# A change to a kernel

A Trainium2 kernel in Tile for eight cores. Each change is traced through the code before it is run; then its result is given, and at the end why.

## The inputs

From the reference program:

~~~python
D_MODEL = 1024
BATCH = 1
SEQ = 1024
DEPTH = 1
CHUNK = 64
HEAD_DIM = 64
D_A = 384
HEADS_A = D_A // HEAD_DIM
D_B = 256
HEADS_B = D_B // HEAD_DIM
D_C = 384
HEADS_C = D_C // HEAD_DIM
D_MIX = D_A + D_B + D_C
IN_COLS = 2 * D_A + 3 * D_B + 2 * D_C
CONV_A_WIDTH = 31
CONV_B_WIDTH = 3
SG_BLOCK = 128
PEER_HEADS = 8
D_KEY = 256
N_KEYS = 128
N_EXPERTS = N_KEYS * N_KEYS
TOPK = 16
PEER_BLOCK = 128
PLE_DIM = 256
EPS = 1e-6
kernel_name = "hybrid_conv_sgmlp_peer_trunk"
_drawn_inputs = setup_float32
def setup_float32(seed: int = 0) -> dict:
    key = jax.random.key(0)
    ks = jax.random.split(key, 24)
    L, D = DEPTH, D_MODEL
    nrm = lambda k, shp, sc: jax.random.normal(k, shp, jnp.float32) * sc
    gain = lambda k, shp: 1.0 + 0.05 * jax.random.normal(k, shp, jnp.float32)
    return {
        "x": nrm(ks[0], (BATCH, SEQ, D), 1.0),
        "p": nrm(ks[1], (DEPTH, BATCH, SEQ, PLE_DIM), 1.0),
        "g_mix": gain(ks[2], (L, D)),
        "w_in": nrm(ks[3], (L, D, IN_COLS), D ** -0.5),
        "conv_a_w": nrm(ks[4], (L, CONV_A_WIDTH, D_A), CONV_A_WIDTH ** -0.5),
        "conv_a_b": nrm(ks[5], (L, D_A), 0.02),
        "ln_a_g": gain(ks[6], (L, D_A)),
        "ln_a_b": nrm(ks[7], (L, D_A), 0.02),
        "conv_b_w": nrm(ks[8], (L, CONV_B_WIDTH, D_B), CONV_B_WIDTH ** -0.5),
        "ln_c_g": gain(ks[9], (L, D_C)),
        "ln_c_b": nrm(ks[10], (L, D_C), 0.02),
        "w_s": nrm(ks[11], (L, HEADS_C, SG_BLOCK, SG_BLOCK), 0.5 * SG_BLOCK ** -0.5),
        "b_s": gain(ks[12], (L, HEADS_C, SG_BLOCK)),
        "w_out": nrm(ks[13], (L, D_MIX, D), D_MIX ** -0.5),
        "g_ffn": gain(ks[14], (L, D)),
        "w_q": nrm(ks[15], (L, D, PEER_HEADS * D_KEY), D ** -0.5),
        "sub_keys": nrm(ks[16], (L, PEER_HEADS, 2, N_KEYS, D_KEY // 2), (D_KEY // 2) ** -0.5),
        "expert_u": nrm(ks[17], (L, N_EXPERTS, D), D ** -0.5),
        "expert_v": nrm(ks[18], (L, N_EXPERTS, D), 0.1),
        "g_ple": gain(ks[19], (L, D)),
        "w_pe": nrm(ks[20], (L, PLE_DIM, D), PLE_DIM ** -0.5),
        "w_pg": nrm(ks[21], (L, D, D), D ** -0.5),
        "g_final": gain(ks[22], (D,)),
    }
def setup_float32(seed=0):
    import zlib
    import numpy as np
    out = dict(_drawn_inputs(seed))
    spreads = {}
    factors = {'conv_a_b': 4.803,
     'ln_a_g': 3.258,
     'ln_a_b': 8.0,
     'ln_c_g': 5.779,
     'ln_c_b': 23.134,
     'b_s': 2.678,
     'g_ffn': 6.657,
     'g_ple': 38.203}
    for name, (base, spread) in spreads.items():
        noise = np.random.default_rng([zlib.crc32(name.encode()), seed]).standard_normal(out[name].shape)
        drawn = base * np.exp(spread * noise) if base else spread * noise
        out[name] = __import__('jax').numpy.asarray(drawn.astype(out[name].dtype))
    for name, factor in factors.items():
        out[name] = (out[name] * factor).astype(out[name].dtype)
    return out
def setup_inputs():
    return {k: jnp.asarray(v).astype(jnp.bfloat16) for k, v in setup_float32(0).items()}
~~~

## The kernel

This version passes the check below.

~~~python
import concourse.bass as bass
from concourse import mybir
F32 = mybir.dt.float32
BF16 = mybir.dt.bfloat16
I32 = mybir.dt.int32
ACT = mybir.ActivationFunctionType
ALU = mybir.AluOpType
AX = mybir.AxisListType
EPS = 1e-6
ET = mybir.EngineType
GROUPS = [list(range(8))]
def input_shard_spec():
    ax = ("core_a", "core_b", "hbm")
    return {
        "p": (None, None, ax, None),
        "expert_u": (None, ax, None),
        "expert_v": (None, ax, None),
    }
SEGS = [(0, 1, 16), (1, 1, 8), (2, 1, 5), (3, 1, 4), (4, 1, 3), (5, 3, 2), (8, 8, 1)]
NCAND = sum(a * b for _, a, b in SEGS)
def kernel(tc, ins, outs):
    nc = tc.nc
    V, S, G, T, Y = nc.vector, nc.scalar, nc.gpsimd, nc.tensor, nc.sync
    out = outs[0]
    pid = Y.partition_id()
    vpid = V.partition_id()
    with (
        tc.sbuf_pool(name="big", bufs=1) as big,
        tc.sbuf_pool(name="cst", bufs=1) as cst,
        tc.sbuf_pool(name="wk", bufs=2) as wk,
        tc.psum_pool(name="pmm", bufs=4) as pmm,
        tc.psum_pool(name="ptp", bufs=2) as ptp,
        tc.psum_pool(name="pg", bufs=2) as pg,
        tc.manual_schedule(engines={ET.PE, ET.Activation, ET.DVE, ET.SP}),
    ):
        B_IN, B_OUT, B_TMP, B_U, B_V, B_N, B_G = 0, 36864, 53248, 69632, 102400, 135168, 151552
        off = {"t": B_TMP, "v": B_V}
        lim = {"t": B_TMP + 16384, "v": B_V + 32768}
        off["g"], lim["g"] = B_G, B_G + 16384
        def tmp(shape, dt_, name, where="t"):
            n = 4 if dt_ in (F32, I32) else 2
            for d in shape[1:]:
                n *= d
            n = (n + 31) // 32 * 32
            o = off[where]
            off[where] = o + n
            assert off[where] <= lim[where], name
            return big.tile(shape, dt_, name=name, offset=o)
        wr = tmp([8, 12, 4, 32], BF16, "wr", "v")
        V.memset(wr[:].rearrange("a g j c -> a (g j c)"), 0.0)
        mhalf = cst.tile([128, 8], F32, name="mhalf")
        V.memset(mhalf[:], -0.5)
        first = cst.tile([128, 1], BF16, name="first")
        S.activation(first[:], mhalf[:, 0:1], ACT.Square)
        ident = cst.tile([128, 128], BF16, name="ident")
        G.memset(ident[:], 1.0)
        G.affine_select(out=ident[:], in_=ident[:], compare_op=ALU.is_equal, fill=0.0, base=0,
                        pattern=[[-1, 128]], channel_multiplier=1)
        m8 = cst.tile([32, 8], F32, name="m8")
        V.memset(m8[:], 1.0)
        V.memset(m8[:, 0:1], 0.0)
        ones1 = cst.tile([1, 128], BF16, name="ones1")
        V.memset(ones1[:], 1.0)
        warm = cst.tile([128, 512], BF16, name="warm")
        V.memset(warm[:], 0.0)
        def keep_warm(num, n=512):
            pw = ptp.tile([128, n], F32, name="tp")
            for _ in range(num):
                T.matmul(pw[:], lhsT=warm[:, 0:128], rhs=warm[:, 0:n], start=True, stop=True)
        keep_warm(12)
        xm = cst.tile([128, 1024], BF16, name="xm")
        xh = tmp([32, 1024], BF16, "xh")
        Y.dma_start(out=xm[:], in_=ins["x"][0, bass.ds(pid * 128, 128), :])
        Y.dma_start(
            out=xh[:],
            in_=ins["x"][0].rearrange("(c r) d -> c r d", r=32)[bass.ds((pid * 4 + 31) % 32, 1)].rearrange(
                "o r d -> (o r) d"
            ),
        )
        rowsA = tmp([8, 128], BF16, "rowsA")
        rowsB = tmp([20, 128], BF16, "rowsB")
        rowsC = tmp([16, 128], BF16, "rowsC")
        S.dma_start(out=rowsA[:], in_=ins["g_mix"][0].rearrange("(c f) -> c f", f=128))
        w_in = big.tile([128, 8, 2304], BF16, name="w_in", offset=B_IN)
        wsrc = ins["w_in"][0].rearrange("(k p) c -> p k c", p=128)
        cab = tmp([1, 384], BF16, "cab")
        bsrow = tmp([6, 128], BF16, "bsrow")
        lng = tmp([128, 384], BF16, "lng")
        lnb = tmp([128, 384], BF16, "lnb")
        ws_n = tmp([128, 6, 128], BF16, "ws_n")
        Y.dma_start(out=w_in[:, :, 0:384], in_=wsrc[:, :, 0:384])
        for j in range(4):
            nk = 8 if j < 3 else 7
            Y.dma_start(out=wr[0:nk, :, j, :], in_=ins["conv_a_w"][0][j : 31 : 4].rearrange("k (g c) -> k g c", c=32))
        Y.dma_start(out=w_in[:, :, 384:768], in_=wsrc[:, :, 384:768])
        Y.dma_start(out=cab[:], in_=ins["conv_a_b"][0:1, :])
        Y.dma_start(out=w_in[:, :, 1920:2304], in_=wsrc[:, :, 1920:2304])
        Y.dma_start(out=rowsB[0:6], in_=ins["conv_b_w"][0].rearrange("k (c f) -> (k c) f", f=128))
        Y.dma_start(out=rowsB[6:9], in_=ins["ln_a_g"][0].rearrange("(c f) -> c f", f=128))
        Y.dma_start(out=rowsB[9:12], in_=ins["ln_a_b"][0].rearrange("(c f) -> c f", f=128))
        Y.dma_start(out=rowsB[12:20], in_=ins["g_ffn"][0].rearrange("(c f) -> c f", f=128))
        Y.dma_start(out=ws_n[:], in_=ins["w_s"][0].rearrange("h i j -> (h i) j").rearrange("(p q) j -> p q j", q=6))
        Y.dma_start(out=w_in[:, :, 1536:1920], in_=wsrc[:, :, 1536:1920])
        Y.dma_start(out=bsrow[:], in_=ins["b_s"][0])
        Y.dma_start(out=lng[:], in_=ins["ln_c_g"][0].partition_broadcast(128))
        Y.dma_start(out=lnb[:], in_=ins["ln_c_b"][0].partition_broadcast(128))
        Y.dma_start(out=w_in[:, :, 1024:1536], in_=wsrc[:, :, 1024:1536])
        Y.dma_start(out=rowsC[0:8], in_=ins["g_ple"][0].rearrange("(c f) -> c f", f=128))
        Y.dma_start(out=rowsC[8:16], in_=ins["g_final"].rearrange("(c f) -> c f", f=128))
        Y.dma_start(out=w_in[:, :, 768:1024], in_=wsrc[:, :, 768:1024])
        w_out = big.tile([128, 8, 1024], BF16, name="w_out", offset=B_OUT)
        wosrc = ins["w_out"][0].rearrange("(k p) c -> p k c", p=128)
        for k0, k1 in ((5, 8), (3, 5), (0, 3)):
            Y.dma_start(out=w_out[:, k0:k1], in_=wosrc[:, k0:k1])
        usrc = ins["expert_u"][0].rearrange("(a b) d -> b a d", b=128)
        uns = []
        for a2 in range(5):
            un = wk.tile([128, 2, 1024], BF16, name="un", tag="st", bufs=5)
            uns.append(un)
            Y.dma_start(out=un[:], in_=usrc[:, 2 * a2 : 2 * a2 + 2, :])
        def rstd_of(ss, scale, eps, nm):
            shape = list(ss.shape)
            l = wk.tile(shape, F32, name="lnt_" + nm, bufs=1)
            V.tensor_scalar(l[:], ss, scale, eps, ALU.mult, ALU.add)
            r = wk.tile(shape, F32, name="rst_" + nm, bufs=1)
            G.tensor_tensor(r[:], l[:], mhalf[0 : shape[0], 0 : shape[1]], ALU.pow)
            return r
        sq = tmp([128, 1024], BF16, "sq")
        sqh = tmp([32, 1024], BF16, "sqh")
        ssx = wk.tile([128, 2, 2], F32, name="ssx")
        V.memset(ssx[:], 1.0)
        lo_, hi_ = slice(0, 512), slice(512, 1024)
        S.activation(sq[:, lo_], xm[:, lo_], ACT.Square, accum_out=ssx[:, 0, 0:1])
        S.activation(sqh[:, lo_], xh[:, lo_], ACT.Square, accum_out=ssx[0:32, 1, 0:1])
        V.scalar_tensor_tensor(sq[:, hi_], xm[:, hi_], 1.0, xm[:, hi_], ALU.mult, ALU.mult, accum_out=ssx[:, 0, 1:2])
        V.scalar_tensor_tensor(sqh[:, hi_], xh[:, hi_], 1.0, xh[:, hi_], ALU.mult, ALU.mult, accum_out=ssx[0:32, 1, 1:2])
        ssm = wk.tile([128, 2], F32, name="ssm")
        V.tensor_tensor(ssm[:], ssx[:, :, 0], ssx[:, :, 1], ALU.add)
        rmh = rstd_of(ssm[:], 1.0 / 1024, EPS, "m")
        rm, rh = rmh[:, 0:1], rmh[0:32, 1:2]
        tpA = ptp.tile([128, 8], BF16, name="tp")
        T.transpose(tpA[:], rowsA[:], ident[0:8, 0:8])
        keep_warm(5)
        colsA = cst.tile([128, 8], F32, name="colsA")
        V.tensor_copy(colsA[:], tpA[:])
        dgm = tmp([128, 128], BF16, "dgm")
        V.tensor_scalar(dgm[:], ident[:], rm, None, ALU.mult)
        rh2 = wk.tile([32, 1], F32, name="rh2")
        V.tensor_tensor(rh2[:], rh, m8[:, bass.ds(vpid, 1)], ALU.mult)
        dgh = tmp([32, 32], BF16, "dgh")
        V.tensor_scalar(dgh[:], ident[0:32, 0:32], rh2[:], None, ALU.mult)
        idr = cst.tile([128, 32], BF16, name="idr")
        for j in range(4):
            G.tensor_copy(idr[32 * j : 32 * j + 32, :], ident[32 * j : 32 * j + 32, 32 * j : 32 * j + 32])
        w4 = cst.tile([128, 12, 8], BF16, name="w4")
        colsB = cst.tile([128, 36], F32, name="colsB")
        lnh = cst.tile([128, 6], F32, name="lnh")
        hb = tmp([128, 1024], BF16, "hb")
        aT = tmp([128, 8, 160], BF16, "aT")
        tms = [pmm.tile([128, 4, 128], F32, name="mm") for _ in range(2)]
        for kk in range(8):
            T.matmul(tms[kk // 4][:, kk % 4, :], lhsT=xm[:, kk * 128 : (kk + 1) * 128], rhs=dgm[:], start=True, stop=True)
        th_ = pmm.tile([128, 8, 32], F32, name="mm")
        for k in range(8):
            T.matmul(th_[:, k, :], lhsT=xh[:, k * 128 : (k + 1) * 128], rhs=dgh[:], start=True, stop=True)
        keep_warm(3)
        V.tensor_tensor(aT[:, 0:4, 32:160], tms[0][:], colsA[:, 0:4].unsqueeze(2).to_broadcast([128, 4, 128]), ALU.mult)
        for k in range(4):
            S.mul(aT[:, 4 + k, 32:160], tms[1][:, k, :], colsA[:, 4 + k : 5 + k])
        V.tensor_tensor(aT[:, :, 0:32], th_[:], colsA[:, 0:8].unsqueeze(2).to_broadcast([128, 8, 32]), ALU.mult)
        dga = tmp([128, 12, 8, 32], BF16, "dga", "v")
        dgb = tmp([128, 6, 128], BF16, "dgb", "v")
        y4 = tmp([128, 12, 156], BF16, "y4", "v")
        def zT(tiles, n0, pool=pmm):
            ps = pool.tile([128, len(tiles), 160 - n0], F32, name="mm" if pool is pmm else "pgm")
            for i, m in enumerate(tiles):
                for k in range(8):
                    T.matmul(ps[:, i, :], lhsT=w_in[:, k, m * 128 : (m + 1) * 128], rhs=aT[:, k, n0:160],
                             start=(k == 0), stop=(k == 7))
            return ps
        yT = tmp([128, 8, 128], BF16, "yT", "v")
        off_ioi = off["g"]
        sg = tmp([128, 3, 160], F32, "sg", "g")
        ya = tmp([128, 3, 161], BF16, "ya", "v")
        G.memset(ya[:, :, 160:161], 0.0)
        pval = pmm.tile([128, 3, 160], F32, name="mm")
        pgate = pmm.tile([128, 3, 160], F32, name="mm")
        for c in range(3):
            for k in range(8):
                T.matmul(pval[:, c, :], lhsT=w_in[:, k, c * 128 : (c + 1) * 128], rhs=aT[:, k, :], start=(k == 0), stop=(k == 7))
        tw4 = ptp.tile([128, 12, 8], BF16, name="tp")
        for g in range(12):
            T.transpose(tw4[:, g, :], wr[:, g].rearrange("a j c -> a (j c)"), ident[0:8, 0:8])
        V.tensor_scalar(w4[:], tw4[:], 0.5, None, ALU.mult)
        def mkdga(c):
            V.tensor_tensor(dga[:, 4 * c : 4 * c + 4], w4[:, 4 * c : 4 * c + 4].unsqueeze(3).to_broadcast([128, 4, 8, 32]),
                            idr[:].unsqueeze(1).unsqueeze(1).to_broadcast([128, 4, 8, 32]), ALU.mult)
        mkdga(0)
        mkdga(1)
        for c in range(3):
            for k in range(8):
                T.matmul(pgate[:, c, :], lhsT=w_in[:, k, (3 + c) * 128 : (4 + c) * 128], rhs=aT[:, k, :], start=(k == 0), stop=(k == 7))
        for c in range(3):
            S.activation(sg[:, c, :], pgate[:, c, :], ACT.Tanh, scale=0.5)
            V.scalar_tensor_tensor(ya[:, c, 0:160], sg[:, c, :], 1.0, pval[:, c, :], ALU.add, ALU.mult)
        for i in range(16):
            q, j = i // 4, i % 4
            e = (V, S, V, G, V, S, V, V, G, V, S, V, V, G, V, V)[i]
            dst = y4[32 * j : 32 * j + 32].rearrange("p (c q) t -> p q c t", q=4)[:, q]
            src = ya[32 * q : 32 * q + 32, :, j + 2 : j + 158]
            if e is S:
                S.copy(dst, src)
            else:
                e.tensor_copy(dst, src)
        mkdga(2)
        pv = pmm.tile([128, 384], F32, name="mm")
        for k in range(8):
            T.matmul(pv[:], lhsT=aT[:, k, 32:160], rhs=w_in[:, k, 1920:2304], start=(k == 0), stop=(k == 7))
        sel = cst.tile([6, 3, 128], BF16, name="sel")
        G.memset(sel[:], 1.0)
        for ci in range(3):
            for cond in (0, 1):
                G.affine_select(
                    out=sel[:, ci, :], in_=sel[:, ci, :], compare_op=ALU.is_ge, fill=0.0,
                    base=128 * ci if cond == 0 else 63 - 128 * ci,
                    pattern=[[1, 128]] if cond == 0 else [[-1, 128]],
                    channel_multiplier=-64 if cond == 0 else 64,
                )
        na = tmp([128, 384], BF16, "na", "v")
        vn = tmp([128, 384], BF16, "vn", "v")
        za = tmp([128, 3, 128], F32, "za", "g")
        tha = tmp([128, 3, 128], F32, "tha", "g")
        def gn_stats(pt, nm, nh, inv=True):
            st = wk.tile([128, nh, 6], F32, name="st" + nm, bufs=1)
            mv = wk.tile([128, nh, 2], F32, name="mv" + nm, bufs=1)
            for q in range(nh):
                V.bn_stats(st[:, q, :], pt[:, q * 64 : (q + 1) * 64])
            for q in range(nh):
                V.bn_aggr(mv[:, q, :], st[:, q, :])
            return mv, rstd_of(mv[:, :, 1], 1.0, EPS, nm) if inv else None
        def gn_apply(pt, dst, mv, r, nh):
            for q in range(nh):
                V.tensor_scalar(dst[:, q * 64 : (q + 1) * 64], pt[:, q * 64 : (q + 1) * 64],
                                mv[:, q, 0:1], r[:, q : q + 1], ALU.subtract, ALU.mult)
        def conv_a(c, pool):
            pc = pool.tile([128, 128], F32, name="pgm" if pool is pg else "mm")
            T.matmul(pc[:], lhsT=ones1[:], rhs=cab[:, c * 128 : (c + 1) * 128], start=True, stop=False, skip_group_check=True)
            for q in range(4):
                for k in range(8):
                    T.matmul(pc[:, 32 * q : 32 * q + 32], lhsT=y4[:, 4 * c + q, 4 * k : 4 * k + 128],
                             rhs=dga[:, 4 * c + q, k, :], start=False, stop=(k == 7), skip_group_check=True)
            return pc
        def branch_a_end(c):
            ta = ptp.tile([128, 128], BF16, name="tp")
            T.transpose(ta[:], na[:, c * 128 : (c + 1) * 128], ident[:])
            S.activation(tha[:, c, :], ta[:], ACT.Tanh, scale=lnh[:, c : c + 1], bias=lnh[:, 3 + c : 4 + c])
            V.tensor_scalar(za[:, c, :], ta[:], lnh[:, c : c + 1], lnh[:, 3 + c : 4 + c], ALU.mult, ALU.add)
            V.scalar_tensor_tensor(yT[:, c, :], tha[:, c, :], 1.0, za[:, c, :], ALU.add, ALU.mult)
        pu = zT((12, 13, 14), 32)
        pc0 = conv_a(0, pg)
        wsT = tmp([128, 6, 128], BF16, "wsT", "v")
        tw = ptp.tile([128, 6, 128], BF16, name="tp")
        for q in range(6):
            T.transpose(tw[:, q, :], ws_n[:, q, :], ident[:])
        tpB = ptp.tile([128, 20], BF16, name="tp")
        T.transpose(tpB[:], rowsB[:], ident[0:20, 0:20])
        uTs = wk.tile([128, 3, 128], BF16, name="uTs", bufs=1)
        S.copy(uTs[:], pu[:])
        mv0, r0_ = gn_stats(pc0[:], "a0", 2)
        mvv, _ = gn_stats(pv[:], "v", 6, False)
        rv = rstd_of(mvv[:, :, 1], 1.0, EPS, "v")
        nmv = wk.tile([128, 6], F32, name="nmv", bufs=1)
        G.tensor_tensor(nmv[:], mvv[:, :, 0], rv[:], ALU.mult)
        G.tensor_scalar(nmv[:], nmv[:], -1.0, None, ALU.mult)
        pc1 = conv_a(1, pg)
        S.copy(wsT[:].rearrange("j h i -> j (h i)").rearrange("j (p q) -> j q p", q=6), tw[:])
        mv1, r1_ = gn_stats(pc1[:], "a1", 2)
        pc2 = conv_a(2, pmm)
        gn_apply(pc0[:], na[:, 0:128], mv0, r0_, 2)
        V.tensor_copy(colsB[:, 0:20], tpB[:])
        for i in range(6):
            V.tensor_scalar(dgb[:, i, :], ident[:], colsB[:, i : i + 1], None, ALU.mult)
        mv2, r2_ = gn_stats(pc2[:], "a2", 2)
        V.memset(wsT[64:128, :, 0:64], 0.0)
        V.tensor_scalar(lnh[:], colsB[:, 6:12], 0.5, None, ALU.mult)
        gn_apply(pc1[:], na[:, 128:256], mv1, r1_, 2)
        pcg = zT((8, 9), 30)
        cg = tmp([128, 2, 130], F32, "cg", "g")
        S.copy(cg[:], pcg[:])
        for q in range(6):
            vs = slice(q * 64, (q + 1) * 64)
            S.activation(vn[:, vs], pv[:, vs], ACT.Identity, bias=nmv[:, q : q + 1], scale=rv[:, q : q + 1])
        pxb = zT((10, 11), 30, pg)
        yb = tmp([128, 2, 130], BF16, "yb", "v")
        V.tensor_tensor(yb[:], cg[:], pxb[:], ALU.mult)
        V.tensor_tensor(vn[:], vn[:], lng[:], ALU.mult)
        V.tensor_tensor(vn[:], vn[:], lnb[:], ALU.add)
        gn_apply(pc2[:], na[:, 256:384], mv2, r2_, 2)
        branch_a_end(0)
        pbg = zT((6, 7), 32)
        h = cst.tile([128, 1024], F32, name="h")
        ss2 = wk.tile([128, 2], F32, name="ss2", bufs=1)
        phs = [pmm.tile([128, 512], F32, name="mm") for _ in range(2)]
        def hmm(n, ks, first, last):
            for i, k in enumerate(ks):
                T.matmul(phs[n][:], lhsT=yT[:, k, :], rhs=w_out[:, k, n * 512 : (n + 1) * 512],
                         start=(first and i == 0), stop=(last and i == len(ks) - 1), skip_group_check=True)
        pcb = pg.tile([128, 2, 128], F32, name="pgm")
        for c in range(2):
            for k in range(3):
                T.matmul(pcb[:, c, :], lhsT=dgb[:, 2 * k + c, :], rhs=yb[:, c, k : 128 + k],
                         start=(k == 0), stop=(k == 2))
        for n in range(2):
            T.matmul(phs[n][:], lhsT=ident[:], rhs=xm[:, n * 512 : (n + 1) * 512], start=True, stop=False, skip_group_check=True)
        pmx = pg.tile([128, 3, 128], F32, name="pgm")
        for c in range(3):
            T.matmul(pmx[:, c, :], lhsT=sel[:, c, :], rhs=bsrow[:], start=True, stop=False, skip_group_check=True)
            for q in range(2):
                hd = 2 * c + q
                T.matmul(pmx[q * 64 : (q + 1) * 64, c, :], lhsT=vn[:, hd * 64 : (hd + 1) * 64], rhs=wsT[:, hd, :],
                         start=False, stop=True, skip_group_check=True)
        V.tensor_tensor(yT[:, 5:8, :], uTs[:], pmx[:], ALU.mult)
        branch_a_end(1)
        branch_a_end(2)
        bg = wk.tile([128, 2, 128], F32, name="bg", bufs=1)
        S.copy(bg[:], pbg[:])
        for n in range(2):
            hmm(n, (5, 6, 7), False, False)
        V.tensor_tensor(yT[:, 3:5, :], bg[:], pcb[:], ALU.mult)
        tpC = ptp.tile([128, 16], BF16, name="tp")
        T.transpose(tpC[:], rowsC[:], ident[0:16, 0:16])
        V.tensor_copy(colsB[:, 20:36], tpC[:])
        un = big.tile([128, 2, 1024], BF16, name="un5", offset=B_IN)
        uns.append(un)
        Y.dma_start(out=un[:], in_=usrc[:, 10:12, :])
        kn = big.tile([128, 16, 128], BF16, name="kn", offset=32768)
        Y.dma_start(out=kn[:], in_=ins["sub_keys"][0].rearrange("h s (kb j) d -> (h s kb) j d", j=16))
        uT = big.tile([128, 16, 8, 128], BF16, name="uT", offset=B_U)
        def u_transpose(n, pool):
            tu = pool.tile([128, 8, 128], BF16, name="tp" if pool is ptp else "mm" if pool is pmm else "pgm")
            for k in range(8):
                T.transpose(tu[:, k, :], uns[n // 2][:, n % 2, k * 128 : (k + 1) * 128], ident[:])
            def evict(e):
                if e is S:
                    S.copy(uT[:, n], tu[:])
                else:
                    V.tensor_copy(uT[:, n], tu[:])
            return evict
        for n in range(2):
            hmm(n, (3, 4), False, False)
        for n in range(2):
            hmm(n, (0, 1), False, False)
        for n in range(2):
            hmm(n, (2,), False, True)
        S.activation(sq[:, 0:512], phs[0][:], ACT.Square, accum_out=ss2[:, 0:1])
        V.tensor_copy(hb[:, 512:1024], phs[1][:])
        V.scalar_tensor_tensor(sq[:, 512:1024], hb[:, 512:1024], 1.0, hb[:, 512:1024], ALU.mult, ALU.mult, accum_out=ss2[:, 1:2])
        S.copy(hb[:, 0:512], phs[0][:])
        evs = [u_transpose(n, (pmm, pmm, ptp, ptp)[n]) for n in range(4)]
        ssf = wk.tile([128, 1], F32, name="ssf")
        V.tensor_tensor(ssf[:], ss2[:, 0:1], ss2[:, 1:2], ALU.add)
        rf = rstd_of(ssf[:], 1.0 / 1024, EPS, "f")
        evs[0](V)
        evs[1](S)
        evs[2](S)
        dgf = tmp([128, 128], BF16, "dgf")
        V.tensor_scalar(dgf[:], ident[:], rf[:], None, ALU.mult)
        evs[3](V)
        nfo = tmp([128, 8, 128], BF16, "nfo", "g")
        for pool, ks in ((pg, (0, 1, 2, 3)), (pg, (4, 5, 6)), (pmm, (7,))):
            tn = pool.tile([128, len(ks), 128], F32, name="pgm" if pool is pg else "mm")
            for i, kk in enumerate(ks):
                T.matmul(tn[:, i, :], lhsT=hb[:, kk * 128 : (kk + 1) * 128], rhs=dgf[:], start=True, stop=True)
            for i, kk in enumerate(ks):
                if len(ks) == 3:
                    S.mul(nfo[:, kk, :], tn[:, i, :], colsB[:, 12 + kk : 13 + kk])
                elif i == 0:
                    V.tensor_tensor(nfo[:, kk : kk + len(ks), :], tn[:],
                                    colsB[:, 12 + kk : 12 + kk + len(ks)].unsqueeze(2).to_broadcast([128, len(ks), 128]), ALU.mult)
        nfa = big.tile([128, 8, 8, 128], BF16, name="nfa", offset=B_N)
        with tc.collective(replica_groups=GROUPS, shared_outs=[nfa[:]], sems=1) as cc:
            inc = cc.remote_dma_broadcast_einops(nfa[:].rearrange("p r k t -> p r (k t)"), nfo[:].rearrange("p k t -> p (k t)"),
                                                 remote_sem=cc.sems[0], repeat="R p f -> S p R f")
            cc.wait_inc(cc.sems[0], inc, acquire=[nfa[:]])
        w_q = big.tile([128, 8, 2048], BF16, name="w_q", offset=B_V)
        G.tensor_copy(w_q[0:1, 0, 0:1], nfo[0:1, 7, 0:1])
        wqs = ins["w_q"][0].rearrange("(k p) c -> p k c", p=128)
        for q in range(4):
            Y.dma_start(out=w_q[:, :, q * 512 : (q + 1) * 512], in_=wqs[:, :, q * 512 : (q + 1) * 512])
            if 0 < q < 3:
                un = wk.tile([128, 2, 1024], BF16, name="un", tag="st", bufs=5)
                uns.append(un)
                Y.dma_start(out=un[:], in_=usrc[:, 10 + 2 * q : 12 + 2 * q, :])
        for n in range(2):
            sl = slice(n * 512, (n + 1) * 512)
            V.tensor_copy(h[:, sl], phs[n][:])
        eng = (S, V, S, V, V)
        for n in range(4, 12):
            u_transpose(n, (pmm, ptp, ptp, pmm, pg, pg)[(n - 4) % 6])(eng[n % 5])
        KT = tmp([128, 16, 8, 16], BF16, "KT", "g")
        for q in range(2):
            tk = ptp.tile([128, 8, 128], BF16, name="tp")
            for i in range(8):
                T.transpose(tk[:, i, :], kn[:, q * 8 + i, :], ident[:])
            src = tk[:].rearrange("p j (m b) -> p m b j", m=16)
            if q == 0:
                S.copy(KT[:, :, :, 0:8], src)
            else:
                V.tensor_copy(KT[:, :, :, 8:16], src)
        lo = sq
        G.tensor_tensor(lo[:], h[:], hb[:], ALU.subtract)
        hTf = cst.tile([128, 8, 128], F32, name="hTf")
        for q in range(2):
            thf = pmm.tile([128, 4, 128], F32, name="mm")
            for k in range(4):
                kk = q * 4 + k
                for i, src in enumerate((hb, lo)):
                    T.matmul(thf[:, k, :], lhsT=src[:, kk * 128 : (kk + 1) * 128], rhs=ident[:], start=(i == 0), stop=(i == 1))
            if q == 0:
                S.copy(hTf[:, 0:4, :], thf[:])
            else:
                V.tensor_copy(hTf[:, 4:8, :], thf[:])
        iobt = cst.tile([128, 128, 8], BF16, name="iobt")
        G.iota(iobt[:], pattern=[[1, 128], [0, 8]], base=0, channel_multiplier=0, allow_small_or_imprecise_dtypes=True)
        ioi = big.tile([128, 16, 128], BF16, name="ioi", offset=off_ioi)
        off["g"] = max(off["g"], off_ioi + 4096)
        G.iota(ioi[:], pattern=[[1, 16], [0, 128]], base=0, channel_multiplier=0, allow_small_or_imprecise_dtypes=True)
        io32 = tmp([128, 4, 128], I32, "io32", "g")
        G.iota(io32[:], pattern=[[0, 4], [1, 128]], base=0, channel_multiplier=0)
        pat = cst.tile([128, NCAND], I32, name="pat")
        o = 0
        for i0, ni, nj in SEGS:
            G.iota(pat[:, o : o + ni * nj], pattern=[[16, ni], [1, nj]], base=i0 * 16, channel_multiplier=0)
            o += ni * nj
        gel = big.tile([128, 16, 1024], BF16, name="gel", offset=B_IN)
        ucount = [0]
        def u_tile(num=1):
            for _ in range(num):
                i = ucount[0]
                ucount[0] += 1
                if i >= 32:
                    return
                hf, a = i // 16, i % 16
                pu_ = pmm.tile([128, 512], F32, name="mm")
                parts = ((0, 64),) if hf == 0 else ((64, 48), (112, 16))
                o = 0
                for t0, n in parts:
                    for k in range(8):
                        T.matmul(pu_[:, o : o + 8 * n].rearrange("p (r t) -> p r t", r=8), lhsT=uT[:, a, k, :],
                                 rhs=nfa[:, :, k, t0 : t0 + n], start=(k == 0), stop=(k == 7))
                    o += 8 * n
                S.activation(gel[:, a, hf * 512 : (hf + 1) * 512], pu_[:], ACT.Gelu_apprx_tanh)
        u_tile(3)
        w_pe = big.tile([128, 2, 1024], BF16, name="w_pe", offset=32768)
        Y.dma_start(out=w_pe[:], in_=ins["w_pe"][0].rearrange("(k p) c -> p k c", p=128))
        off["k"], lim["k"] = B_OUT, B_OUT + 32768
        semb = tmp([128, 8, 2, 128], F32, "semb", "k")
        qT = tmp([128, 16, 128], BF16, "qT", "k")
        v16 = cst.tile([128, 8, 2, 16], F32, name="v16")
        for g4 in range(4):
            pq = pg.tile([128, 4, 128], F32, name="pgm")
            for i in range(4):
                m = g4 * 4 + i
                for k in range(8):
                    T.matmul(pq[:, i, :], lhsT=w_q[:, k, m * 128 : (m + 1) * 128], rhs=nfo[:, k, :],
                             start=(k == 0), stop=(k == 7))
            S.copy(qT[:, g4 * 4 : g4 * 4 + 4, :], pq[:])
            u_tile()
            if g4 > 1:
                u_transpose(8 + 2 * g4, ptp)(S)
                u_transpose(9 + 2 * g4, ptp)(V)
            pss = pg.tile([128, 4, 128], F32, name="pgm")
            for i in range(4):
                m = g4 * 4 + i
                T.matmul(pss[:, i, :], lhsT=qT[:, m, :], rhs=KT[:, m].rearrange("p b j -> p (b j)"), start=True, stop=True)
            h0 = g4 * 2
            V.scalar_tensor_tensor(
                semb[:, h0 : h0 + 2].rearrange("p r s k -> p (r s) k").bitcast(I32), pss[:].bitcast(I32), -128, io32[:],
                ALU.bitwise_and, ALU.bitwise_or)
            pairs = [(h0 + i // 2, i % 2) for i in range(4)]
            mrs = []
            for hh, s in pairs:
                V.max(v16[:, hh, s, 0:8], semb[:, hh, s, :])
            for hh, s in pairs:
                mr = wk.tile([128, 128], F32, name="mr", bufs=4)
                V.match_replace(mr[:], v16[:, hh, s, 0:8], semb[:, hh, s, :], -3.0e38)
                mrs.append(mr)
            for (hh, s), mr in zip(pairs, mrs):
                V.max(v16[:, hh, s, 8:16], mr[:])
        u_tile()
        vw = big.tile([128, 16, 1024], BF16, name="vw", offset=B_V)
        vsrc = ins["expert_v"][0].rearrange("(a b) d -> b a d", b=128)
        for q in range(2):
            Y.dma_start(out=vw[:, q * 8 : q * 8 + 8], in_=vsrc[:, q * 8 : q * 8 + 8])
        tab_i = tmp([128, 8, 2, 16], I32, "tab_i", "k")
        V.tensor_scalar(tab_i[:], v16[:].bitcast(I32), 127, None, ALU.bitwise_and)
        tabx = tmp([128, 2, 16, 8, 16], BF16, "tabx", "k")
        u_tile(2)
        for s in range(2):
            S.copy(tabx[:, s], tab_i[:, :, s, :].rearrange("p h i -> p i h").unsqueeze(3).to_broadcast([128, 16, 8, 16]))
        cand = tmp([128, 8, NCAND], F32, "cand", "k")
        o = 0
        for i0, ni, nj in SEGS:
            V.tensor_tensor(
                cand[:, :, o : o + ni * nj].rearrange("p h (i j) -> p h i j", i=ni),
                v16[:, :, 0, i0 : i0 + ni].unsqueeze(3).to_broadcast([128, 8, ni, nj]),
                v16[:, :, 1, 0:nj].unsqueeze(2).to_broadcast([128, 8, ni, nj]),
                ALU.add,
            )
            o += ni * nj
        V.scalar_tensor_tensor(cand[:].bitcast(I32), cand[:].bitcast(I32), -256,
                               pat[:].unsqueeze(1).to_broadcast([128, 8, NCAND]), ALU.bitwise_and, ALU.bitwise_or)
        tv = tmp([128, 8, 16], F32, "tv", "k")
        mr2 = tmp([128, 8, NCAND], F32, "mr2", "k")
        for r in range(8):
            V.max(tv[:, r, 0:8], cand[:, r, :])
        for r in range(8):
            V.match_replace(mr2[:, r, :], tv[:, r, 0:8], cand[:, r, :], -3.0e38)
        for r in range(8):
            V.max(tv[:, r, 8:16], mr2[:, r, :])
        u_tile(3)
        ge = tmp([128, 8, 16], F32, "ge", "k")
        V.tensor_tensor(ge[:], tv[:], tv[:, :, 0:1].to_broadcast([128, 8, 16]), ALU.subtract)
        S.activation(ge[:], ge[:], ACT.Exp)
        pi = tmp([128, 2, 8, 16], I32, "pi", "k")
        V.tensor_scalar(pi[:, 0], tv[:].bitcast(I32), 240, 4, ALU.bitwise_and, ALU.logical_shift_right)
        V.tensor_scalar(pi[:, 1], tv[:].bitcast(I32), 15, None, ALU.bitwise_and)
        pib = tmp([128, 2, 8, 16], BF16, "pib", "k")
        V.tensor_copy(pib[:], pi[:])
        kT = cst.tile([128, 3, 128], BF16, name="kT")
        gsum = wk.tile([128, 8], F32, name="gsum")
        gcp = tmp([128, 8, 16], BF16, "gcp", "k")
        eqs, pes_ = [], []
        for s in range(2):
            eq = big.tile([128, 16, 128], BF16, name="eq%d" % s, offset=B_OUT + s * 4096)
            eq4 = eq[:].rearrange("p i (h k) -> p i h k", h=8)
            V.tensor_tensor(eq4, pib[:, s].unsqueeze(1).to_broadcast([128, 16, 8, 16]),
                            ioi[:].rearrange("p i (h k) -> p i h k", h=8), ALU.is_equal)
            V.tensor_tensor(eq4, eq4, tabx[:, s], ALU.mult)
            V.tensor_tensor(eq[:, 0:8, :], eq[:, 0:8, :], eq[:, 8:16, :], ALU.add)
            eqs.append(eq)
        V.tensor_reduce(gsum[:], ge[:], AX.X, ALU.add)
        V.reciprocal(gsum[:], gsum[:])
        V.tensor_tensor(gcp[:], ge[:], gsum[:].unsqueeze(2).to_broadcast([128, 8, 16]), ALU.mult)
        u_tile(2)
        for s in range(2):
            pe_ = ptp.tile([128, 128], F32, name="tp")
            for i in range(8):
                T.matmul(pe_[:], lhsT=eqs[s][:, i, :], rhs=ident[:], start=(i == 0), stop=(i == 7))
            V.tensor_copy(kT[:, s, :], pe_[:])
        pgt = ptp.tile([128, 128], BF16, name="tp")
        T.transpose(pgt[:], gcp[:].rearrange("p h k -> p (h k)"), ident[:])
        V.tensor_copy(kT[:, 2, :], pgt[:])
        u_tile()
        grv = big.tile([128, 4, 8, 512], BF16, name="grv", offset=B_OUT)
        gcs = [big.tile([128, 8, 16, 32], BF16, name="gc%d" % (c % 2), offset=B_G + (c % 2) * 8192) for c in range(4)]
        def act_mult(c, a0, a1):
            gsrc = grv[:, c].rearrange("p r (a t) -> p a r t", a=16)[:, a0:a1]
            for col, tg, t0, s0, n in {
                0: ((0, 64, 0, 0, 32),), 1: ((0, 64, 32, 0, 32),), 2: ((512, 48, 0, 0, 32),),
                3: ((512, 48, 32, 0, 16), (896, 16, 0, 16, 16)),
            }[c]:
                gv = gel[:, a0:a1, col : col + 8 * tg].rearrange("p a (r t) -> p a r t", r=8)[:, :, :, t0 : t0 + n]
                V.tensor_tensor(gv, gv, gsrc[:, :, :, s0 : s0 + n], ALU.mult)
        ohs = {}
        def build_oh(j):
            oh = wk.tile([128, 2, 128, 8], BF16, name="oh", tag="st", bufs=5)
            tt = j * 8
            def bc(i):
                return kT[:, i, tt : tt + 8].unsqueeze(1).to_broadcast([128, 128, 8])
            V.tensor_tensor(oh[:, 0], iobt[:], bc(0), ALU.is_equal)
            if j % 2 == 1:
                G.tensor_tensor(oh[:, 0], oh[:, 0], bc(2), ALU.mult)
            else:
                V.tensor_tensor(oh[:, 0], oh[:, 0], bc(2), ALU.mult)
            V.tensor_tensor(oh[:, 1], iobt[:], bc(1), ALU.is_equal)
            ohs[j] = oh
        def use_oh(j):
            oh = ohs[j]
            c, b8 = j // 4, j % 4
            gcv = gcs[c][:].rearrange("p s a t -> p (s a) t")
            for q in range(2):
                pgm = pg.tile([128, 4, 128], F32, name="pgm")
                for t in range(4):
                    T.matmul(pgm[:, t, :], lhsT=oh[:, 1, :, q * 4 + t], rhs=oh[:, 0, :, q * 4 + t], start=True, stop=True)
                t0 = b8 * 8 + q * 4
                S.copy(gcv[:, :, t0 : t0 + 4], pgm[:].rearrange("p t a -> p a t"))
        with tc.collective(replica_groups=GROUPS, shared_outs=[grv[:, c] for c in range(4)], sems=4) as cc:
            build_oh(0)
            build_oh(1)
            for j in range(16):
                if j + 2 < 16:
                    build_oh(j + 2)
                use_oh(j)
                if j % 4 == 3:
                    c = j // 4
                    inc = cc.remote_dma_broadcast_einops(
                        grv[:, c], gcs[c][:].rearrange("p s a t -> p s (a t)"),
                        remote_sem=cc.sems[c], rearrange="R P S F -> S P R F")
                    cc.wait_inc(cc.sems[c], inc, acquire=[grv[:, c]])
                if j == 9 or j == 13:
                    c = (j - 9) // 4
                    act_mult(c, 0, 8)
                    act_mult(c, 8, 16)
                u_tile()
        done = 0
        while ucount[0] < 32:
            u_tile()
        for c in (2, 3):
            for q in range(4):
                act_mult(c, q * 4, q * 4 + 4)
        off["l"], lim["l"] = B_OUT, B_OUT + 32768
        pn = tmp([128, 256], BF16, "pn", "l")
        Y.dma_start(out=pn[:], in_=ins["p"][0, 0])
        w_pg = big.tile([128, 8, 1024], BF16, name="w_pg", offset=B_U)
        Y.dma_start(out=w_pg[:], in_=ins["w_pg"][0].rearrange("(k p) c -> p k c", p=128))
        pT = tmp([128, 2, 128], BF16, "pT", "l")
        pesT = tmp([128, 8, 128], F32, "pesT", "l")
        onec = cst.tile([128, 1], BF16, name="onec")
        V.memset(onec[:], 1.0 / 1024)
        onesf = tmp([64, 128], F32, "onesf", "l")
        V.memset(onesf[:], 1.0)
        def late_weights(part):
            if part == 0:
                tp2 = ptp.tile([128, 2, 128], BF16, name="tp")
                for k in range(2):
                    T.transpose(tp2[:, k, :], pn[:, k * 128 : (k + 1) * 128], ident[:])
                V.tensor_copy(pT[:], tp2[:])
            elif part < 3:
                m0 = (part - 1) * 4
                pp = pg.tile([128, 4, 128], F32, name="pgm")
                for m in range(4):
                    for k in range(2):
                        T.matmul(pp[:, m, :], lhsT=w_pe[:, k, (m0 + m) * 128 : (m0 + m + 1) * 128], rhs=pT[:, k, :],
                                 start=(k == 0), stop=(k == 1))
                S.mul(pesT[:, m0 : m0 + 4, :], pp[:], 0.5)
            else:
                for k in range((part - 3) * 4, (part - 3) * 4 + 4):
                    if k % 2 == 0:
                        S.mul(w_pg[:, k, :], w_pg[:, k, :], colsB[:, 20 + k : 21 + k])
                    else:
                        V.tensor_scalar(w_pg[:, k, :], w_pg[:, k, :], colsB[:, 20 + k : 21 + k], None, ALU.mult)
        groups = [(0, 64), (64, 48), (112, 16)]
        psd, prc, o_ = [], [], 0
        for gi, (t0, n) in enumerate(groups):
            psd.append(big.tile([128, 8, 8, n], BF16, name="psd%d" % gi, offset=B_U + 16384 + o_))
            prc.append(big.tile([128, 8, 8 * n], BF16, name="prc%d" % gi, offset=B_N + o_))
            o_ += 128 * n
        oa = big.tile([128, 8, 1024], BF16, name="oa", offset=B_G)
        nT = tmp([128, 8, 128], BF16, "nT", "l")
        outv = out[0].rearrange("(r p) d -> p r d", p=128)
        def v_tile(gi, dt_):
            t0, n = groups[gi]
            po = pmm.tile([128, 8, n], F32, name="mm")
            for a in range(16):
                T.matmul(po[:].rearrange("p r t -> p (r t)"), lhsT=vw[:, a, dt_ * 128 : (dt_ + 1) * 128],
                         rhs=gel[:, a, t0 * 8 : (t0 + n) * 8], start=(a == 0), stop=(a == 15))
            if dt_ % 2 == 0 or gi == 2:
                S.copy(psd[gi][:, :, dt_, :], po[:])
            else:
                V.tensor_copy(psd[gi][:, :, dt_, :], po[:])
        def v_send(gi, cc):
            inc = cc.remote_dma_broadcast_einops(prc[gi][:], psd[gi][:].rearrange("p r k t -> p r (k t)"),
                                                 remote_sem=cc.sems[gi], rearrange="R P S F -> S P R F")
            cc.wait_inc(cc.sems[gi], inc, acquire=[prc[gi][:]])
        def tail(gi, cc):
            t0, n = groups[gi]
            ts_ = slice(t0, t0 + n)
            hg_ = hTf[:, :, ts_]
            nTg = nT[:, :, ts_]
            nm = "g%d" % gi
            sqb = tmp([128, 8, n], BF16, "sqb" + nm, "l")
            if gi < 2:
                side = tmp([128, 8 * n], F32, "side" + nm, "l")
                G.tensor_tensor(side[:], prc[gi][:, 6, :], prc[gi][:, 7, :], ALU.add)
                G.tensor_tensor(side[:], side[:], prc[gi][:, 5, :], ALU.add)
                for r in range(5):
                    V.tensor_tensor(hg_, hg_, prc[gi][:, r, :].rearrange("p (k t) -> p k t", k=8), ALU.add)
                    if r == 2:
                        yield
                add_ = side[:].rearrange("p (k t) -> p k t", k=8)
            else:
                ps = pg.tile([128, 8, n], F32, name="pgm")
                for r in range(8):
                    T.matmul(ps[:].rearrange("p k t -> p (k t)"), lhsT=ident[:], rhs=prc[gi][:, r, :],
                             start=(r == 0), stop=(r == 7))
                add_ = ps[:]
            V.tensor_tensor(nTg, hg_, add_, ALU.add)
            S.activation(sqb[:], nTg, ACT.Square)
            if gi < 2:
                V.tensor_tensor(hg_, hg_, add_, ALU.add)
            yield
            if gi == 2:
                pz_ = pg.tile([128, 8, n], F32, name="pgm")
                pz = [(pz_, 0)] * 2
            else:
                pz = [(pg.tile([128, 4, n], F32, name="pgm"), 0), (pmm.tile([128, 4, n], F32, name="mm"), 4)]
            def gates(ms):
                for m in ms:
                    pt_, b_ = pz[m // 4]
                    for k in range(8):
                        T.matmul(pt_[:, m - b_, :], lhsT=w_pg[:, k, m * 128 : (m + 1) * 128], rhs=nT[:, k, ts_],
                                 start=(k == 0), stop=(k == 7))
            if gi == 2:
                gates(range(0, 1))
            pss = ptp.tile([n, 1], F32, name="tp")
            for k in range(8):
                T.matmul(pss[:], lhsT=sqb[:, k, :], rhs=onec[:], start=(k == 0), stop=(k == 7))
            sse = wk.tile([n, 1], F32, name="sse" + nm, bufs=1)
            V.tensor_scalar(sse[:], pss[:], 4.0, 4.0 * EPS, ALU.mult, ALU.add)
            rp = wk.tile([n, 1], F32, name="rp" + nm, bufs=1)
            G.tensor_tensor(rp[:], sse[:], mhalf[0:n, 0:1], ALU.pow)
            drp = tmp([n, n], F32, "drp" + nm, "l")
            if gi == 2:
                yield
                V.tensor_tensor(hg_, hg_, add_, ALU.add)
                gates(range(1, 4))
                yield
                gates(range(4, 7))
                V.tensor_scalar(drp[:], ident[0:n, 0:n], rp[:], None, ALU.mult)
                yield
            else:
                V.tensor_scalar(drp[:], ident[0:n, 0:n], rp[:], None, ALU.mult)
                yield
            rbc = tmp([128, n], F32, "rbc" + nm, "l")
            def spread():
                prb = ptp.tile([128, n], F32, name="tp")
                T.matmul(prb[:], lhsT=onesf[0:n, :], rhs=drp[:], start=True, stop=True)
                V.tensor_copy(rbc[:], prb[:])
            gt = tmp([128, 8, n], F32, "gt" + nm, "l")
            hgf = tmp([128, 8, n], BF16, "hgf" + nm, "l")
            def mult(a):
                pt_, b_ = pz[a.start // 4]
                V.tensor_tensor(gt[:, a], pt_[:, a.start - b_ : a.stop - b_], rbc[:].unsqueeze(1).to_broadcast([128, a.stop - a.start, n]), ALU.mult)
                S.activation(gt[:, a], gt[:, a], ACT.Tanh)
            def stt(a):
                V.scalar_tensor_tensor(gt[:, a], gt[:, a], 1.0, pesT[:, a, ts_], ALU.add, ALU.mult)
            def addh(a):
                V.tensor_tensor(hg_[:, a], hg_[:, a], gt[:, a], ALU.add)
                S.activation(sqb[:, a], hg_[:, a], ACT.Square)
            def fin():
                V.tensor_tensor(hgf[:], hg_, colsB[:, 28:36].unsqueeze(2).to_broadcast([128, 8, n]), ALU.mult)
            if gi == 2:
                spread()
                gates(range(7, 8))
                w = slice(0, 8)
                mult(w)
                yield
                stt(w)
                addh(w)
                fin()
            else:
                a, b = slice(0, 4), slice(4, 8)
                gates(range(0, 2))
                spread()
                gates(range(2, 4))
                mult(a)
                gates(range(4, 8))
                stt(a)
                mult(b)
                addh(a)
                yield
                stt(b)
                yield
                addh(b)
                yield
                fin()
            yield
            pse = ptp.tile([n, 1], F32, name="tp")
            for k in range(8):
                T.matmul(pse[:], lhsT=sqb[:, k, :], rhs=onec[:], start=(k == 0), stop=(k == 7))
            see = wk.tile([n, 1], F32, name="see" + nm, bufs=1)
            V.tensor_scalar(see[:], pse[:], EPS, None, ALU.add)
            re = wk.tile([n, 1], F32, name="re" + nm, bufs=1)
            G.tensor_tensor(re[:], see[:], mhalf[0:n, 0:1], ALU.pow)
            yield
            phos = [ptp.tile([n, 3, 128], BF16, name="tp"), pmm.tile([n, 5, 128], BF16, name="mm")]
            for k in range(8):
                T.transpose(phos[0][:, k, :] if k < 3 else phos[1][:, k - 3, :], hgf[:, k, :], ident[:])
            yield
            ob = tmp([n, 1024], BF16, "ob" + nm, "l")
            S.mul(ob[:, 0:384], phos[0][:].rearrange("p k d -> p (k d)"), re[:])
            V.tensor_scalar(ob[:, 384:1024], phos[1][:].rearrange("p k d -> p (k d)"), re[:], None, ALU.mult)
            inc = cc.remote_dma_broadcast_einops(oa[ts_], ob[:], remote_sem=cc.sems[3 + gi], repeat="R p f -> S p R f")
            cc.wait_inc(cc.sems[3 + gi], inc, acquire=[oa[ts_]])
            yield
            if gi == 1:
                Y.dma_start(out=outv[64:80], in_=oa[64:80])
                yield
                S.copy(oa[96:97, 0, 0:1], oa[96:97, 0, 0:1])
                Y.dma_start(out=outv[80:112], in_=oa[80:112])
            else:
                Y.dma_start(out=outv[ts_], in_=oa[ts_])
            yield
        with tc.collective(replica_groups=GROUPS, shared_outs=[p_[:] for p_ in prc] + [oa[:]], sems=6) as cc:
            for d in range(8):
                v_tile(0, d)
                if d >= 2 and d < 7:
                    late_weights(d - 2)
            v_send(0, cc)
            t_ = tail(0, cc)
            for d in range(8):
                v_tile(1, d)
                for _ in range((0, 1, 1, 1, 2, 1, 1, 0)[d]):
                    next(t_)
            v_send(1, cc)
            t1 = tail(1, cc)
            for d in range(8):
                v_tile(2, d)
                if d == 0:
                    next(t_)
                    next(t_)
                if d == 1:
                    next(t_)
                    next(t1)
                if d == 2:
                    next(t1)
                if d == 6:
                    next(t1)
            S.copy(oa[0:1, 0, 0:1], oa[0:1, 0, 0:1])
            v_send(2, cc)
            next(t_)
            t2 = tail(2, cc)
            next(t1)
            keep_warm(1)
            for t_ in (t2, t1, t1, t2, t1, t1, t2, t1, t2, t1, t1):
                next(t_)
            for t_ in (t2, t2, t2, t2, t2, t1, t2):
                next(t_)
~~~

## The check

Each version is built for the chip and then run in the instruction-level simulator with its race detector on. The run must end, and the outputs must be finite and agree with the reference within bounds. A version can fail by a data race, a semaphore race, a deadlock, NaN or inf, wrong values, a read of memory that it has not written, or a refusal by the build. The simulator fills memory that was never written with NaN and refuses most reads of bytes that still belong to an earlier tile. Tile gives a tile its slot at its first write; tiles of one tag take their slots in the order in which the code first writes them, while other ready work may be reordered; a deadlock over slots is found when the kernel is built.

## Change 1, to the kernel above

~~~diff
--- before.py
+++ after.py
@@ -185,9 +185,10 @@
         G.memset(ya[:, :, 160:161], 0.0)
         pval = pmm.tile([128, 3, 160], F32, name="mm")
         pgate = pmm.tile([128, 3, 160], F32, name="mm")
-        for c in range(3):
+        def pval_mm(c):
             for k in range(8):
                 T.matmul(pval[:, c, :], lhsT=w_in[:, k, c * 128 : (c + 1) * 128], rhs=aT[:, k, :], start=(k == 0), stop=(k == 7))
+        pval_mm(0)
         tw4 = ptp.tile([128, 12, 8], BF16, name="tp")
         for g in range(12):
             T.transpose(tw4[:, g, :], wr[:, g].rearrange("a j c -> a (j c)"), ident[0:8, 0:8])
@@ -197,6 +198,9 @@
                             idr[:].unsqueeze(1).unsqueeze(1).to_broadcast([128, 4, 8, 32]), ALU.mult)
         mkdga(0)
         mkdga(1)
+        mkdga(2)
+        pval_mm(1)
+        pval_mm(2)
         for c in range(3):
             for k in range(8):
                 T.matmul(pgate[:, c, :], lhsT=w_in[:, k, (3 + c) * 128 : (4 + c) * 128], rhs=aT[:, k, :], start=(k == 0), stop=(k == 7))
@@ -212,7 +216,6 @@
                 S.copy(dst, src)
             else:
                 e.tensor_copy(dst, src)
-        mkdga(2)
         pv = pmm.tile([128, 384], F32, name="mm")
         for k in range(8):
             T.matmul(pv[:], lhsT=aT[:, k, 32:160], rhs=w_in[:, k, 1920:2304], start=(k == 0), stop=(k == 7))
@@ -256,6 +259,11 @@
             S.activation(tha[:, c, :], ta[:], ACT.Tanh, scale=lnh[:, c : c + 1], bias=lnh[:, 3 + c : 4 + c])
             V.tensor_scalar(za[:, c, :], ta[:], lnh[:, c : c + 1], lnh[:, 3 + c : 4 + c], ALU.mult, ALU.add)
             V.scalar_tensor_tensor(yT[:, c, :], tha[:, c, :], 1.0, za[:, c, :], ALU.add, ALU.mult)
+        mvv, _ = gn_stats(pv[:], "v", 6, False)
+        rv = rstd_of(mvv[:, :, 1], 1.0, EPS, "v")
+        nmv = wk.tile([128, 6], F32, name="nmv", bufs=1)
+        G.tensor_tensor(nmv[:], mvv[:, :, 0], rv[:], ALU.mult)
+        G.tensor_scalar(nmv[:], nmv[:], -1.0, None, ALU.mult)
         pu = zT((12, 13, 14), 32)
         pc0 = conv_a(0, pg)
         wsT = tmp([128, 6, 128], BF16, "wsT", "v")
@@ -267,11 +275,6 @@
         uTs = wk.tile([128, 3, 128], BF16, name="uTs", bufs=1)
         S.copy(uTs[:], pu[:])
         mv0, r0_ = gn_stats(pc0[:], "a0", 2)
-        mvv, _ = gn_stats(pv[:], "v", 6, False)
-        rv = rstd_of(mvv[:, :, 1], 1.0, EPS, "v")
-        nmv = wk.tile([128, 6], F32, name="nmv", bufs=1)
-        G.tensor_tensor(nmv[:], mvv[:, :, 0], rv[:], ALU.mult)
-        G.tensor_scalar(nmv[:], nmv[:], -1.0, None, ALU.mult)
         pc1 = conv_a(1, pg)
         S.copy(wsT[:].rearrange("j h i -> j (h i)").rearrange("j (p q) -> j q p", q=6), tw[:])
         mv1, r1_ = gn_stats(pc1[:], "a1", 2)
@@ -283,21 +286,28 @@
         mv2, r2_ = gn_stats(pc2[:], "a2", 2)
         V.memset(wsT[64:128, :, 0:64], 0.0)
         V.tensor_scalar(lnh[:], colsB[:, 6:12], 0.5, None, ALU.mult)
+        V.tensor_tensor(vn[:], vn[:], lng[:], ALU.mult)
+        V.tensor_tensor(vn[:], vn[:], lnb[:], ALU.add)
         gn_apply(pc1[:], na[:, 128:256], mv1, r1_, 2)
         pcg = zT((8, 9), 30)
         cg = tmp([128, 2, 130], F32, "cg", "g")
-        S.copy(cg[:], pcg[:])
         for q in range(6):
             vs = slice(q * 64, (q + 1) * 64)
             S.activation(vn[:, vs], pv[:, vs], ACT.Identity, bias=nmv[:, q : q + 1], scale=rv[:, q : q + 1])
+        S.copy(cg[:], pcg[:])
         pxb = zT((10, 11), 30, pg)
         yb = tmp([128, 2, 130], BF16, "yb", "v")
         V.tensor_tensor(yb[:], cg[:], pxb[:], ALU.mult)
-        V.tensor_tensor(vn[:], vn[:], lng[:], ALU.mult)
-        V.tensor_tensor(vn[:], vn[:], lnb[:], ALU.add)
         gn_apply(pc2[:], na[:, 256:384], mv2, r2_, 2)
         branch_a_end(0)
         pbg = zT((6, 7), 32)
+        pmx = pg.tile([128, 3, 128], F32, name="pgm")
+        for c in range(3):
+            T.matmul(pmx[:, c, :], lhsT=sel[:, c, :], rhs=bsrow[:], start=True, stop=False, skip_group_check=True)
+            for q in range(2):
+                hd = 2 * c + q
+                T.matmul(pmx[q * 64 : (q + 1) * 64, c, :], lhsT=vn[:, hd * 64 : (hd + 1) * 64], rhs=wsT[:, hd, :],
+                         start=False, stop=True, skip_group_check=True)
         h = cst.tile([128, 1024], F32, name="h")
         ss2 = wk.tile([128, 2], F32, name="ss2", bufs=1)
         phs = [pmm.tile([128, 512], F32, name="mm") for _ in range(2)]
@@ -312,13 +322,6 @@
                          start=(k == 0), stop=(k == 2))
         for n in range(2):
             T.matmul(phs[n][:], lhsT=ident[:], rhs=xm[:, n * 512 : (n + 1) * 512], start=True, stop=False, skip_group_check=True)
-        pmx = pg.tile([128, 3, 128], F32, name="pgm")
-        for c in range(3):
-            T.matmul(pmx[:, c, :], lhsT=sel[:, c, :], rhs=bsrow[:], start=True, stop=False, skip_group_check=True)
-            for q in range(2):
-                hd = 2 * c + q
-                T.matmul(pmx[q * 64 : (q + 1) * 64, c, :], lhsT=vn[:, hd * 64 : (hd + 1) * 64], rhs=wsT[:, hd, :],
-                         start=False, stop=True, skip_group_check=True)
         V.tensor_tensor(yT[:, 5:8, :], uTs[:], pmx[:], ALU.mult)
         branch_a_end(1)
         branch_a_end(2)
~~~

### Trace

1. Hunks in order.
 - `pval` matmuls become `pval_mm(c)`: c=0 before the `tw4` transposes, c=1,2 after the `mkdga` calls (pool `pmm`).
 - `mkdga(2)` moves ahead of `pgate` (writes `dga[:, 8:12]`).
 - `pv` statistics, `rv` and `nmv` move ahead of `pu`.
 - The two DVE operations that multiply `vn` by `lng` and add `lnb` move ahead of `gn_apply(pc1...)`.
 - `S.copy(cg...)` moves behind the six `vn` activations.
 - The `pmx` allocation and matmuls move ahead of `phs` and `pcb` (pool `pg`).

2. Splitting `pval`: do the groups sharing one bank damage one another? The tile is 3·160·4 = 1920 bytes, one bank. Group c=0 runs k=0..7, closing with `stop=(k == 7)`, before c=1 starts. The Trainium skill's PSUM page says a starting matmul clears written-bits over the bank but not the data; c=0 needs no further accumulation, so its values stay. The transposes between go to a `ptp` tile, another bank. The first reader of `pval` is the `scalar_tensor_tensor` into `ya`, later than all three groups. Sound.

3. `mkdga(2)` earlier: it reads `w4[:, 8:12]`, written whole by `V.tensor_scalar(w4[:], tw4[:], 0.5, ...)` above it, and `idr`, filled by GPSIMD copies above. It writes `dga[:, 8:12]`, first consumed by `conv_a(2, ...)`. DVE waits for `tw4`, which PE issues after only `pval_mm(0)`; PE needs nothing from `mkdga` until `conv_a`. No cycle there.

4. `pv` statistics earlier: `gn_stats(pv[:], "v", 6, False)` reads `pv` after its eight matmuls in the code. `rv` needs `mhalf`, set near the top. `nmv` then reads `mvv` and `rv`, both produced immediately above. Nothing is read before its producer.

5. The `vn` hunk. In the new code the order is:
 `V.tensor_tensor(vn[:], vn[:], lng[:], ALU.mult)`,
 `V.tensor_tensor(vn[:], vn[:], lnb[:], ALU.add)`,
 `gn_apply(pc1...)`, `pcg = zT((8, 9), 30)`, then `S.activation(vn[:, vs], pv[:, vs], ACT.Identity, ...)` for q=0..5.
 Who writes `vn` before the first multiply? Its creation is `vn = tmp([128, 384], BF16, "vn", "v")`, an address only. Between it and the multiply, DVE, ACT and GPSIMD lines write `sel`, statistics, `uTs`, `wsT`, `na`, `colsB`, `dgb`, `lnh`. None names `vn`. The six activations, q=0 on columns 0:64 through q=5 on 320:384, are the sole filling writers and come afterwards.

6. Could scheduling put the activations first? Dependencies follow the traced order: the multiply is recorded earlier, so the activations become later writers waiting on it (write after read). DVE and Activation are in `manual_schedule`, so their code order is kept. No edge runs from the activations to the multiply.

7. Might the bytes have been written by an earlier tile? Sizes from `B_V`: `wr` 3072, `dga` 6144, `dgb` 1536, `y4` 3744, `yT` 2048, `ya` 966 rounded to 992, `na` 768. So `vn` begins at 3072+6144+1536+3744+2048+992+768 = 18304 past `B_V`, for 768 bytes. The other earlier tiles lie in regions `t`, `g`, `B_IN`, `B_OUT` or other pools; `w_q` and `vw` reuse `B_V` only later. The bytes are fresh, hence unwritten NaN fill under the check.

8. What would follow if the read were tolerated? The activations overwrite all 384 columns with the normalised value, so the multiply and add are lost. `pmx` would use `vn` without `ln_c_g` (scaled 5.779) and `ln_c_b` (scaled 23.134): finite but wrong outputs. That is a second consequence, met later.

9. `cg` after the activations: `pcg` is copied later on ACT, and `yb` reads `cg` afterwards. `pbg` takes a free `pmm` slot: of `pv, pu, pc2, pcg`, `pu`'s is released first, by the `uTs` copy, ahead of the activations, which wait only on `pv`, `nmv`, `rv` and the DVE lines. No loop.

10. `pmx` earlier: `pg` order becomes `pc0, pc1, pxb, pmx, pcb`. `pmx` takes `pc1`'s slot, released by `gn_apply(pc1...)`; `pcb` takes `pxb`'s, released by the `yb` multiply. Both precede in DVE order without needing `pmx`. Its operands `sel`, `bsrow`, `vn`, `wsT` have writers above. Within the bank, each c finishes before the next start. This closes.

11. Weighing: the other moves hold. The multiply reading `vn` before any write occurs on every schedule and precedes the lost-gain error. The forecast is a read of never-written memory at that multiply, with wrong values only as a fallback if such a read were let through.

Verdict before the run: it reads memory that it has not written, or goes out of bounds (chance of passing: 2 in 100).

### Result

The version read memory that it had not written, or went out of bounds.

~~~text
concourse.bass_interp.WorkerFailure: Worker process crashed during simulation: 1 (exit code 1), 2 (exit code 1), 3 (exit code 1), 4 (exit code 1), 5 (exit code 1), 6 (exit code 1), 7 (exit code 1), 8 (exit code 1)
Worker 1 raised RuntimeError: Attempt to read data for sbuf tensor vn_379 (id: 54) accessed memory that's uninitialized
(The other workers' errors are in this exception's `raised`, and on stderr.)
~~~

## Trying a fix

Step 5 found this fault: `vn_379` in the message is the tile `vn`, read by the moved multiply by `lng`. The repair must put both DVE lines behind all six activations and before `pmx`; the spot before `S.copy(cg...)` keeps them ahead of `yb`.

~~~diff
--- before.py
+++ after.py
@@ -287,6 +287,4 @@
         V.memset(wsT[64:128, :, 0:64], 0.0)
         V.tensor_scalar(lnh[:], colsB[:, 6:12], 0.5, None, ALU.mult)
-        V.tensor_tensor(vn[:], vn[:], lng[:], ALU.mult)
-        V.tensor_tensor(vn[:], vn[:], lnb[:], ALU.add)
         gn_apply(pc1[:], na[:, 128:256], mv1, r1_, 2)
         pcg = zT((8, 9), 30)
@@ -295,4 +293,6 @@
             vs = slice(q * 64, (q + 1) * 64)
             S.activation(vn[:, vs], pv[:, vs], ACT.Identity, bias=nmv[:, q : q + 1], scale=rv[:, q : q + 1])
+        V.tensor_tensor(vn[:], vn[:], lng[:], ALU.mult)
+        V.tensor_tensor(vn[:], vn[:], lnb[:], ALU.add)
         S.copy(cg[:], pcg[:])
         pxb = zT((10, 11), 30, pg)
~~~

The six activations fill all 384 columns before the multiply and add, so the read is defined and gain and bias survive into `pmx`. The new risk is a wait cycle: DVE now waits for the activations before `yb`. They need only `pv`, `nmv` and `rv`, whose DVE statistics come earlier, and `pmx` needs `pc1`'s slot, freed before the multiply. No tile or byte is added, so a second hidden fault is the main doubt. Chance of passing: 93 in 100.

The patched version passed the check.

The run confirms that the patched version passes; it was not run on a chip. The patch cures the fault and gives up the lead of the multiply and add over `gn_apply(pc1...)`; they stay ahead of `yb`. The multiply's wait for the activations is a direct one that the patch makes, but `yb` already came after them: the change had put `S.copy(cg[:], pcg[:])` behind them, and `yb` reads `cg`. No run tested the other hunks alone.

## Why change 1 failed

Tile takes dependencies from code order, so a read waits only for writes that the code places before it. The check itself forbids a DVE multiply such as this one to read bytes never written. In the passing kernel the six activations stood before the multiply and the add, which protected both.

A chip would be harmed too (not run): by the code, the late activations overwrite all 384 columns, so `pmx` would use `vn` without `ln_c_g` and `ln_c_b`.

The trace in hindsight. The forecast before the change's run was right, by the right cause. Step 5 decided it, with step 6 showing that no edge reverses the order. One detail of step 5 is false: "Between it and the multiply, DVE, ACT and GPSIMD lines write `sel`". The `sel` lines stand before `vn = tmp(...)`; the finding is unaffected.

Step 7 holds too: `vn` begins 18304 bytes past `B_V`, where no earlier tile has written.

The first result settles that the read is refused, so step 8's wrong values were not reached in that run. The patched version does not have that second fault, since its activations precede the multiply and the add. No step rested on left-out lines.

To carry over. When in-place operations on a tile are moved earlier, check that the lines which first fill that tile still stand ahead of them; code order, not intent, sets which write the read depends on.
